# A change to a kernel

A Trainium2 kernel in raw Bass. Each change is traced through the code before it is run; then its result is given, and at the end why.

## The inputs

From the reference program:

~~~python
D_MODEL = 1024
BATCH = 1
SEQ = 1024
DEPTH = 1
DEC_BATCH = 8
DEC_SEQ = 16
PAST_LEN = 512
CHUNK = 64
QUERY_BLOCK = CHUNK
N_HEADS = 8
HEAD_DIM = 64
ATT_WIDTH = N_HEADS * HEAD_DIM
N_IDX_HEADS = 8
IDX_DIM = 64
MAX_TOPK = 256
D_RNN = D_MODEL
N_RNN_BLOCKS = 8
RNN_BLOCK = D_RNN // N_RNN_BLOCKS
CONV_WIDTH = 4
LRU_C = 8.0
N_GROUPS = 4
EXPERTS_PER_GROUP = 4
N_EXPERTS = N_GROUPS * EXPERTS_PER_GROUP
TOP_K_EXPERTS = 2
D_EXPERT = 256
ROPE_THETA = 10000.0
LN_EPS = 1e-5
DN_ALPHA = (2.0 * DEPTH) ** 0.25
DN_BETA = (8.0 * DEPTH) ** -0.25
SPLITS = (ATT_WIDTH, ATT_WIDTH, ATT_WIDTH, N_IDX_HEADS * IDX_DIM, IDX_DIM, N_IDX_HEADS,
          D_RNN, D_RNN, D_MODEL, D_MODEL)
D_IN_PROJ = int(sum(SPLITS))
SPLIT_POINTS = tuple(int(v) for v in np.cumsum(SPLITS)[:-1])
kernel_name = 'hybrid_dsa_rglru_hmoe_stream'
~~~

The reference program's inputs, by name, type and shape:

~~~text
x_prompt: float32 [1, 1024, 1024]
x_sample: float32 [8, 16, 1024]
cache_k: float32 [1, 8, 512, 8, 64]
cache_v: float32 [1, 8, 512, 8, 64]
cache_k_idx: float32 [1, 8, 512, 64]
state_conv: float32 [1, 8, 3, 1024]
state_h: float32 [1, 8, 1024]
w_in: float32 [1, 1024, 6216]
conv_w: float32 [1, 4, 1024]
conv_b: float32 [1, 1024]
w_rg_a: float32 [1, 8, 128, 128]
b_rg_a: float32 [1, 1024]
w_rg_x: float32 [1, 8, 128, 128]
b_rg_x: float32 [1, 1024]
lru_lambda: float32 [1, 1024]
w_branch_attn: float32 [1, 512, 1024]
w_branch_rnn: float32 [1, 1024, 1024]
w_out: float32 [1, 1024, 1024]
ln1_g: float32 [1, 1024]
ln1_b: float32 [1, 1024]
w_router_group: float32 [1, 1024, 4]
b_router_group: float32 [1, 4]
w_router_expert: float32 [1, 1024, 16]
b_router_expert: float32 [1, 16]
w_gate_up: float32 [1, 16, 1024, 512]
w_down: float32 [1, 16, 256, 1024]
ln2_g: float32 [1, 1024]
ln2_b: float32 [1, 1024]
~~~

## The kernel

This version passes the check below. Parts that the changes do not touch are left out, as marked.

~~~python
import numpy as np
import concourse.bass as bass
from concourse import mybir
D = 1024
KB = D // 128
PROMPT, BATCH_S, SEQ_S, PAST = 1024, 8, 16, 512
TP = PROMPT // 128
TOK = PROMPT + BATCH_S * SEQ_S
TT = TOK // 128
H, HD = 8, 64
CHUNK = 64
LS = PAST + SEQ_S
LK = PAST + 128
NSEL_P, NSEL_S = 256, LS // 4
RB, RC = 3, TOK // 3
E, DE = 16, 256
MS = 192
MR = MS // 2
MT_MAX = TOK // MS
GB, DB = 3, 3
ALPHA = 2.0 ** 0.25
EPS = 1e-5
BIG = 1e30
COL = dict(q=0, k=512, v=1024, qi=1536, ki=2048, xr=2120, gr=3144, ga=4168, gb=5192)
ZIN = 6216
CHUNKS = [("qi", 1536, 256), ("qi", 1792, 256), ("kw", 2048, 72), ("q", 0, 256), ("q", 256, 256),
          ("k", 512, 256), ("k", 768, 256), ("v", 1024, 256), ("v", 1280, 256)]
NCH = len(CHUNKS)
NV = 40
def host_constants():
    half = HD // 2
    freqs = (np.float32(10000.0) ** (-np.arange(half, dtype=np.float32) / np.float32(half))).astype(np.float32)
    pos = np.concatenate([np.arange(PROMPT), PAST + np.tile(np.arange(SEQ_S), BATCH_S)]).astype(np.float32)
# ... lines 34 to 42 left out
    misc = np.concatenate([ident, same_q, of_batch, np.tile(prio[None], (128, 1)), eps], axis=1)
# ... lines 44 to 46 left out
def build(nc, I, O):
    f32, f32r, bf16, i32 = mybir.dt.float32, mybir.dt.float32r, mybir.dt.bfloat16, mybir.dt.int32
    ALU, ACT, AX = mybir.AluOpType, mybir.ActivationFunctionType, mybir.AxisListType
    def sb(name, shape, at, dt=f32):
        return nc.alloc_sbuf_tensor_at(name, shape, dt, offset=at)
    sem_names = {}
    def sem(name):
        sem_names[name] = nc.alloc_semaphore(name)
        return sem_names[name]
    def wait(eng, s, v):
        if not isinstance(v, int) or v > 0:
            eng.wait_ge(s, v)
    A0 = 16512
    at = [A0]
    def small(name, shape, dt=f32, size=4):
        n = size
        for s in shape[1:]:
            n *= s
        t = sb(name, shape, at[0], dt)
        at[0] += (n + 31) // 32 * 32
        return t
    ROPE = small("rope", [128, TT, 128])
    MISC = small("misc", [128, 128 + 128 + 8 + 20 + 1])
    IDB = small("ident_bf16", [128, 128], bf16, 2)
    RBM = small("same_query_of_batch_bf16", [128, BATCH_S, 128], bf16, 2)
    JUNK = sb("compare_out", [128, 1024], at[0] - 2048, bf16)
    VEC = small("channel_vectors", [128, KB, NV])
    HB = small("half_gate_biases", [128, KB, 2])
    SPV = small("lru_rate", [128, KB, 8])
    WI = small("index_head_weights", [128, TT, H])
    RBIAS = small("router_bias", [128, 20])
    THR = small("threshold_bits", [128, 7], i32)
    CAND = small("candidate_bits", [128, 7], i32)
    KEEP = small("kept_bits", [128, 7], i32)
    CNT = small("counts", [128, 7])
    MX = small("row_max", [128, 8 * H + BATCH_S])
    NMX = small("minus_row_max", [128, 8 * H + BATCH_S])
    SUMS = small("row_sum", [128, 8 * H + BATCH_S])
    RSUM = small("inverse_row_sum", [128, 8 * H + BATCH_S])
    RTT = small("rope_tmp", [128, 256])
    A1 = at[0]
    IDENT = MISC[:, 0:128]
    SAMEQ = MISC[:, 128:256]
    OFB = MISC[:, 256:264]
    PRIO = MISC[:, 264:284]
# ... lines 92 to 98 left out
    END = 229344
    XH = sb("x_hi", [128, KB, TOK], XHo, f32r)
    XL = sb("x_lo", [128, KB, TOK], XLo, f32r)
    XIN = sb("x_in", [128, 3, D], R2)
    QT = sb("q_T", [128, 4, TOK], R2)
    KT = sb("k_T", [128, 4, TOK], R2 + 18432)
    QIT = sb("qi_T", [128, 4, TOK], R3)
    V = sb("v", [128, TT, 512], R3)
    KIT = sb("ki_T", [128, TOK], R4)
    QDB = sb("q_sample_pairs", [128, BATCH_S, 4, 32], R4)
# ... lines 109 to 113 left out
    SC = sb("scores", [128, o + LK], R5)
    BDEC = sb("mask_sample_bf16", [128, LK], R5 + 4 * (o + LK), bf16)
    B01 = sb("mask_tiles_0_1", [128, 256], R5 + 4 * (o + LK) + 2 * LK)
    WRAW = sb("w_raw", [128, 2, 4, 256], R6)
    WH = sb("w_hi", [128, 2, KB, 256], R6 + 8192, f32r)
    WL = sb("w_lo", [128, 2, KB, 256], R6 + 8192 + 16384, f32r)
    Z = sb("z", [128, 2, 256], R6 + 40960)
    ROT = sb("roped", [128, 2, 256], R6 + 43008)
    assert R6 + 45056 <= END, (R6 + 45056, END)
    b = R2
    RL = sb("relu_dots", [128, 4, 512], b)
    QDI = sb("qi_sample", [64, BATCH_S, H, SEQ_S], b + 8192)
    WQ = sb("w_query", [128, BATCH_S, 128], b + 12288)
    KIC = sb("ki_cache", [128, 2, 4, 64], b + 16384)
    KDI = sb("ki_cache_T", [64, 2, 512], b + 18432)
    RLD = sb("relu_dots_sample", [128, LK], b + 22528)
    QSEL = sb("wi_spread", [128, 128], b + 32256)
    WCOL = sb("wi_column", [128, BATCH_S], b + 25088)
    VIN = sb("vectors_in", [128, D], b + 25600)
    VTMP = sb("vec_tmp", [128, 10, KB], b + 30720)
    OWN = sb("own_new_keys", [128, 2, 128], b + 31232)
    AH = sb("attn_hi", [128, 4, TOK], R6, f32r)
    AL = sb("attn_lo", [128, 4, TOK], R2, f32r)
    P = sb("p", [128, 2, 1024], R6 + 18432)
    PT = sb("p_T", [128, 2, 1024], R6 + 18432 + 8192)
    ON = sb("attn_out", [128, 2, 512], R6 + 18432 + 16384)
    KC = sb("k_cache", [128, 4, 512], R2 + 36864)
    VC = sb("v_cache", [128, 2, 4, 512], R6 + 18432)
    KTD = sb("k_cache_T", [128, 4, 512], R2 + 36864 + 8192 - 0)
    PD = sb("p_sample", [128, LK], R6 + 18432 + 16384)
    PTD = sb("p_sample_T", [128, 5, 128], R6 + 18432 + 16384 + 2560)
    assert R6 + 18432 + 16384 + 5120 <= END
    RING = END - 12288 - 32
    RRAW = sb("ring_raw", [128, 2, 4, 128], RING)
    RHI = sb("ring_hi", [128, 2, 4, 128], RING + 4096, f32r)
    RLO = sb("ring_lo", [128, 2, 4, 128], RING + 8192, f32r)
    MERG = sb("merged", [128, KB, TOK], R2 + 18432)
    SG = sb("sigmoid", [128, TOK], A0)
    M2 = R2 + 18432 + 36864
    RNN = sb("rnn", [128, KB, TOK], M2)
    RNL = sb("rnn_lo", [128, KB, TOK], M2, f32r)
    W0 = M2 + 36864
    XP = sb("conv_in", [128, 3 + PROMPT + BATCH_S * 19], W0)
    ACC = sb("conv_acc", [128, 3 + PROMPT + BATCH_S * 19], W0 + 4736)
    TI = sb("gate_i", [128, TOK], W0 + 2 * 4736)
    SQ = sb("a_squared", [128, TOK], W0 + 2 * 4736 + 4608)
    assert W0 + 2 * 4736 + 2 * 4608 <= RING, (W0 + 2 * 4736 + 2 * 4608, RING)
    WRG = sb("w_rg", [128, 2, 128], W0 + 2 * 4736 + 2 * 4608)
    OUTC = sb("conv_and_h_out", [128, KB, 36], A1 - 1152)
    OUTR = sb("conv_and_h_rows", [36, D], R2 + 4608)
    XC = sb("conv_out", [128, TOK], R2)
    TA = sb("gate_a", [128, TOK], R2 + 4608)
    AA = sb("decay", [128, TOK], R2 + 9216)
    HH = sb("hidden", [128, TOK], R2 + 13824)
    RNH0 = sb("rnn_hi_0", [128, 4, TOK], R2, f32r)
    RNH1 = sb("rnn_hi_1", [128, 4, TOK], W0, f32r)
    MH = sb("merged_hi", [128, KB, TOK], XHo, f32r)
    ML = sb("merged_lo", [128, KB, TOK], R2 + 18432, f32r)
    YACC = sb("y", [128, TT, D], XLo)
    MT = sb("mix_T", [128, TOK], R2)
    X1T = sb("x1_T", [128, KB, TOK], R2 + 18432)
    LGT = sb("logits_T", [20, TOK], R2 + 8704)
    LNP = sb("ln_params", [128, 4, D], M2)
    C0 = M2 + 16384
    RLG = sb("router", [128, KB, 20], C0)
    LG = sb("logits", [128, TT, 20], C0 + 640)
# ... lines 180 to 182 left out
    BEFORE = sb("earlier_tokens", [128, 128], A0)
    ONES = sb("ones", [128, 128], A0 + 512)
    ST = sb("ln_stats", [128, TT, 54], A0 + 1024)
    SLOTF = sb("slot_f32", [128, 2, TT], A0 + 2976)
    SLOT = sb("slot", [128, 2, TT], A0 + 3072, i32)
    EOFF = sb("expert_offset", [128, 2, E], A0 + 3168)
    NMAXF = sb("largest_expert_f32", [128, 1], A0 + 3296)
    NMAX = sb("largest_expert", [128, 1], A0 + 3328, i32)
    M3 = C0 + 9216
    WG = [sb(f"w_gate_up_{i}", [128, KB, 2 * DE], a) for i, a in enumerate((M3, XHo, XHo + 16384))]
    WD = [sb(f"w_down_{i}", [128, 2, D], M3 + 16384 + 8192 * i) for i in range(DB)]
    assert M3 + 16384 + 8192 * DB <= END
    XG = sb("expert_rows", [MR, 2, 2, D], R2)
    XGT = sb("expert_rows_T", [128, 2, KB, MS], R2 + 18432)
    YE = sb("expert_out", [MR, 2, 2, D], R2 + 30720)
    HE = sb("expert_hidden", [128, 2, 2, MS], R2 + 47104)
    SE = sb("expert_silu", [128, 2, 2, MS], R2 + 50176)
    assert R2 + 50176 + 3072 <= M2
    ZERO = sb("zeros", [MR, D], W0 + 2 * 4736 + 4608)
    YG = sb("gathered_expert_out", [128, 4, 2, D], XHo)
    XS = nc.dram_tensor("x1_by_expert", (E * TOK, D), f32, kind="Internal").ap()
    YS = nc.dram_tensor("y_by_expert", (E * TOK, D), f32, kind="Internal").ap()
    XS_1, YS_1 = [a[0:E * MS, :].rearrange("(e h p) d -> e p h d", e=E, h=2) for a in (XS, YS)]
    XS_N, YS_N = [a[E * MS:, :].rearrange("(e j h p) d -> e j p h d", e=E, j=MT_MAX - 1, h=2) for a in (XS, YS)]
    WG_D = I["w_gate_up"].rearrange("e (k p) n -> e p k n", p=128)
    WD_D = I["w_down"].rearrange("e (k p) n -> e p k n", p=128)
    PS = nc.alloc_psum_tensor("psum", [128, 8, 512], f32)
# ... lines 210 to 219 left out
    s_ddot = sem("ddot")
    s_dexp = sem("dexp")
    s_dmax = sem("dmax")
    s_dot = sem("dot")
# ... lines 224 to 235 left out
    s_kdi = sem("kdi")
# ... lines 237 to 274 left out
    s_setup = sem("setup")
    s_sp = sem("sp")
# ... lines 277 to 280 left out
    s_vc = [sem(f"vc{i}") for i in range(2)]
    s_vec = sem("vec")
    s_vout = sem("vout")
    s_vps = sem("vps")
    s_wcol = sem("wcol")
    s_wl = sem("wl")
    s_wraw = [sem(f"wraw{i}") for i in range(2)]
    s_wrg = sem("wrg")
    s_x1 = sem("x1")
    s_xc = sem("xc")
    s_xh = sem("x_hi_ready")
    s_xin = [sem(f"xin{i}") for i in range(3)]
    s_xl = sem("x_lo_ready")
# ... lines 294 to 297 left out
    s_za = sem("za")
    s_zev = sem("zev")
    s_zt = sem("zt")
    s_ztev = sem("ztev")
# ... lines 302 to 338 left out
    s_ost = sem("overflow_out_stored")
    def w_cols(w, k0, nk, c0):
        return w.rearrange("(k p) n -> p k n", p=128)[:, k0:k0 + nk, c0:c0 + 128]
    pieces = []
# ... lines 343 to 357 left out
    NPIECE = len(pieces)
# ... lines 359 to 368 left out
    def bank_of(i, c):
        return PS[:, 3 * (i % 2) + c, 0:RC]
    def storing(gi):
        return CHUNKS[gi // TT][0] in ("k", "kw")
    def stores_before(gi, parity):
        return len([x for x in range(gi) if storing(x) and x % 2 == parity])
    def turned(gi):
        return len([x for x in range(gi + 1) if CHUNKS[x // TT][0] != "v"])
    NG = TT * NCH
    NTURN = turned(NG - 1)
    B_GI = 3 * TT
    UNITS = [(t, k0, min(512, 128 * (t + 1) - k0)) for t in range(2, TP) for k0 in range(0, 128 * (t + 1), 512)]
    DOTS = [(t, k0, n, h) for (t, k0, n) in UNITS for h in range(H)]
    ND = len(DOTS)
    XT0 = 2 * TT
    reader = {"ga": "act", "ba": "dve", "xr": "act", "gr": "act", "gb": "act", "br": "dve", "mx": "act"}
    def piece_done(p):
        i = max(i for i, b in enumerate(blocks) if b[2] <= p)
        if p == blocks[i][2] + blocks[i][3] - 1:
            return s_set, 3 * (i + 1)
        return s_rused, len([1 for _, _, p0, n in blocks for q in range(p0, p0 + n - 1) if q <= p])
    def reads_until(i, eng):
        return len([b for b in blocks[:i + 1] if reader[b[0]] == eng])
    def mm3(out, ah, al, bh, bl, first, last):
        nc.tensor.matmul(out, ah, bh, start=first, stop=False)
        nc.tensor.matmul(out, al, bh, start=False, stop=False)
        return nc.tensor.matmul(out, ah, bl, start=False, stop=last)
    def wk(name):
        return I["w_in"].rearrange("(k p) n -> p k n", p=128)
    def x_rows(t):
        return I["x_prompt"][128 * t:128 * t + 128, :] if t < TP else I["x_sample"]
    def overflowing(eng):
        return eng.value_load(NMAX[0:1, 0:1], min_val=0, max_val=TOK) > MS
    def route(dve, v, link):
        def bc(x, n):
            return x.unsqueeze(2).broadcast_to([128, TT, n])
        def first_max(x, mx, tmp, tm, hot, prio, n):
            link(v.tensor_reduce(mx, x, AX.X, ALU.max))
            link(v.tensor_tensor(tmp, x, bc(mx, n), ALU.is_equal))
            link(v.tensor_tensor(tmp, tmp, prio.unsqueeze(1).broadcast_to([128, TT, n]), ALU.mult))
            link(v.tensor_reduce(tm, tmp, AX.X, ALU.max))
            link(v.tensor_tensor(hot, tmp, bc(tm, n), ALU.is_equal))
        lg, le = LG[:, :, 0:4], LG[:, :, 4:20]
        first_max(lg, G1[:, 0, :], G4[:, 3, :, :], G1[:, 1, :], G4[:, 0, :, :], PRIO[:, 16:20], 4)
        v.tensor_tensor(G4[:, 1, :, :], lg, bc(G1[:, 0, :], 4), ALU.subtract).then_inc(s_rdif, 1)
        dve.wait_ge(s_rtx, 1)
        link(v.tensor_reduce(G1[:, 2, :], G4[:, 2, :, :], AX.X, ALU.add))
# ... lines 416 to 424 left out
        first_max(lm, G1[:, 8, :], G16[:, 3, :, :], G1[:, 7, :], G16[:, 4, :, :], PRIO[:, 0:16], 16)
        v.tensor_tensor(G1[:, 4, :], G1[:, 8, :], G1[:, 6, :], ALU.subtract).then_inc(s_rdif, 1)
        dve.wait_ge(s_rtx, 2)
        link(v.tensor_scalar(G1[:, 9, :], G1[:, 5, :], 1.0, None, ALU.add))
# ... lines 429 to 431 left out
        hot, before = (G16[:, 2, :, :], G16[:, 4, :, :]), G16[:, 6, :, :]
# ... lines 433 to 450 left out
    with nc.Block() as block:
        @block.sync
        def _(sp):
            sp.dma_start(MISC[:, :], I["c_misc"]).then_inc(s_misc, 16)
            rows = [("conv_w", 4), ("conv_b", 1), ("b_rg_a", 1), ("b_rg_x", 1),
                    ("lru_lambda", 1), ("state_conv", 24), ("state_h", 8)]
            for t in range(TT):
                wait(sp, s_xps, 2 * (t - 2))
                sp.dma_start(XIN[:, t % 3, :], x_rows(t)).then_inc(s_xin[t % 3], 16)
                if t == 2:
                    r = 0
                    for name, n in rows:
                        sp.dma_start(VIN[r:r + n, :], I[name]).then_inc(s_const, 16)
                        r += n
                    sp.dma_start(ROPE[:, :, :], I["c_rope"]).then_inc(s_const, 16)
                    sp.dma_start(RBIAS[:, 0:4], I["b_router_group"].broadcast_to([128, 4])).then_inc(s_const, 16)
                    sp.dma_start(RBIAS[:, 4:20], I["b_router_expert"].broadcast_to([128, 16])).then_inc(s_const, 16)
            def load_chunk(c):
                for half in range(2):
                    wait(sp, s_wl, 2 * (c - 1) + half + 1)
                    c0, w = CHUNKS[c][1:]
                    sp.dma_start(WRAW[:, half, :, 0:w],
                                 I["w_in"].rearrange("(k p) n -> p k n", p=128)[:, 4 * half:4 * half + 4, c0:c0 + w]
                                 ).then_inc(s_wraw[half], 16)
            load_chunk(0)
            load_chunk(1)
            for c, (name, c0, w) in enumerate(CHUNKS):
                if c >= 1 and c + 1 < NCH:
                    load_chunk(c + 1)
                if name == "kw":
                    sp.wait_ge(s_xl, XT0)
# ... lines 482 to 484 left out
                for t in range(TT):
                    gi = TT * c + t
                    if storing(gi):
# ... lines 488 to 491 left out
                        else:
                            dst = O["new_k_idx_prompt"][128 * t:128 * t + 128, :] if t < TP else O["new_k_idx_sample"]
                        sp.dma_start(dst, ROT[:, gi % 2, 0:(256 if name == "k" else 64)]).then_inc(s_kout[gi % 2], 16)
                if c == 3:
                    for b_ in range(2, BATCH_S):
# ... lines 497 to 502 left out
            for t in range(TT):
                sp.wait_ge(s_zev, TT * (NCH - 1) + t + 1)
                dst = O["new_v_prompt"][128 * t:128 * t + 128, :] if t < TP else O["new_v_sample"]
                sp.dma_start(dst, V[:, t, :]).then_inc(s_vout, 16)
            sp.wait_ge(s_vout, 16 * TT)
            sp.wait_ge(s_ot, TP)
# ... lines 509 to 599 left out
        def _(pool):
            g = nc.gpsimd
            step = [0]
            def link(ins):
                step[0] += 1
                ins.then_inc(s_pool, 1)
                pool.wait_ge(s_pool, step[0])
            def split_chunk(c):
                w = CHUNKS[c][2]
                for half in range(2):
                    pool.wait_ge(s_wraw[half], 16 * (c + 1))
                    wait(pool, s_za, TT * (c - 1))
                    ks = slice(4 * half, 4 * half + 4)
                    link(g.tensor_copy(WH[:, c % 2, ks, 0:w], WRAW[:, half, :, 0:w]))
                    g.tensor_tensor(WL[:, c % 2, ks, 0:w], WRAW[:, half, :, 0:w],
                                    WH[:, c % 2, ks, 0:w].bitcast(f32), ALU.subtract).then_inc(s_wl, 1)
            split_chunk(0)
            pool.wait_ge(s_xl, XT0)
            g.memset(WQ[:, :, :], 0.0).then_inc(s_setup, 1)
            for c, (name, c0, w) in enumerate(CHUNKS):
                if c + 1 < NCH:
                    split_chunk(c + 1)
                if name == "v":
                    continue
                nh = 1 if name == "kw" else 4
                for t in range(TT):
                    gi = TT * c + t
                    s = gi % 2
                    if gi == 0:
                        pool.wait_ge(s_const, 16 * 10)
                    pool.wait_ge(s_zev, gi + 1)
                    wait(pool, s_rot, gi)
                    wait(pool, s_zt, gi - 1)
                    if stores_before(gi, s):
                        pool.wait_ge(s_kout[s], 16 * stores_before(gi, s))
                    z = Z[:, s, 0:64 * nh].rearrange("p (h d) -> p h d", h=nh)
                    r = ROT[:, s, 0:64 * nh].rearrange("p (h d) -> p h d", h=nh)
# ... lines 637 to 645 left out
                    else:
                        g.tensor_tensor(r, r, tmp, ALU.add).then_inc(s_rot, 1)
            pool.wait_ge(s_dav, BATCH_S)
            g.memset(ZERO[:, :], 0.0).then_inc(s_zero, 1)
            for p_ in range(NPIECE):
                pool.wait_ge(s_rraw[p_ % 2], 16 * (p_ // 2 + 1))
                if p_ >= 2:
                    pool.wait_ge(*piece_done(p_ - 2))
                link(g.tensor_copy(RHI[:, p_ % 2, :, :], RRAW[:, p_ % 2, :, :]))
                g.tensor_tensor(RLO[:, p_ % 2, :, :], RRAW[:, p_ % 2, :, :],
                                RHI[:, p_ % 2, :, :].bitcast(f32), ALU.subtract).then_inc(s_rlo, 1)
            pool.wait_ge(s_slot, 1)
            with pool.If(overflowing(pool)):
                pool.wait_ge(s_st, 16 * 4)
                g.memset(XG[:, 0, 0, :], 0.0).then_inc(s_oz, 1)
                pool.wait_ge(s_of, 16 * E * (MT_MAX - 1) * 2)
            pool.wait_ge(s_fill, 16 * 2 * E)
            for t in range(TT):
                for c in range(2):
                    g.indirect_dma_start(XS, bass.IndirectOffsetOnAxis(SLOT[:, c, t:t + 1], 0), YACC[:, t, :], None
                                         ).then_inc(s_scat, 16)
            for i in range(2):
                pool.wait_ge(s_yst[i], 16 * (E // 2))
            def gather(ys):
                for t in range(TT):
                    wait(pool, s_comb, t - 3)
                    for c in range(2):
                        g.indirect_dma_start(YG[:, t % 4, c, :], None, ys,
                                             bass.IndirectOffsetOnAxis(SLOT[:, c, t:t + 1], 0)).then_inc(s_yg[t % 4], 16)
# ... lines 675 to 677 left out
            with pool.If(n_max > MS):
                pool.wait_ge(s_ost, 16 * E * (MT_MAX - 1))
                gather(YS)
        @block.tensor
        def _(pe):
# ... lines 683 to 698 left out
            pe.wait_ge(s_xl, XT0)
            pe.wait_ge(s_vec, 1)
            def transpose_group(gi):
                j = turned(gi)
                pe.wait_ge(s_rot, gi + 1)
                wait(pe, s_ztev, j - 2)
                for k in range(1 if CHUNKS[gi // TT][0] == "kw" else 2):
                    last = tr(PS[:, 4 + (j - 1) % 2, 128 * k:128 * k + 128], ROT[:, gi % 2, 128 * k:128 * k + 128], IDENT)
                last.then_inc(s_zt, 1)
            def indexer():
                pe.wait_ge(s_ztev, turned(B_GI - 1))
                for d, (t, k0, n, h) in enumerate(DOTS):
                    hp, r = h // 2, 64 * (h % 2)
                    wait(pe, s_relu, d - 3)
                    mm(PS[:, 4 + d % 4, 0:n], QIT[r:r + 64, hp, 128 * t:128 * t + 128],
                       KIT[r:r + 64, k0:k0 + n], start=True, stop=True).then_inc(s_dot, 1)
                pe.wait_ge(s_relu, ND)
                pe.wait_ge(s_wcol, 1)
                mm(PS[:, 4, 0:BATCH_S], QSEL[:, :], OFB, start=True, stop=True).then_inc(s_dps, 1)
                pe.wait_ge(s_wcol, 2)
                for b_ in range(BATCH_S):
                    pe.wait_ge(s_kic[b_ % 2], 16 * (b_ // 2 + 1))
                    wait(pe, s_kdi, b_)
                    for j in range(4):
                        last = tr(PS[0:64, 5, 128 * j:128 * j + 128], KIC[:, b_ % 2, j, :], IDENT)
                    last.then_inc(s_kit, 1)
                    pe.wait_ge(s_kdi, b_ + 1)
                    wait(pe, s_rld, b_)
                    q = QDI[:, b_, :, :].rearrange("d h q -> d (h q)")
                    mm(PS[:, 6, :], q, KDI[:, b_ % 2, :], start=True, stop=True)
                    mm(PS[:, 7, 0:128], q, KIT[0:64, PROMPT:TOK], start=True, stop=True).then_inc(s_ddot, 1)
                    pe.wait_ge(s_rld, b_ + 1)
                    mm(PS[:, 2, :], WQ[:, b_, :], RLD[:, 0:512], start=b_ == 0, stop=b_ == BATCH_S - 1)
                    mm(PS[:, 3, 0:128], WQ[:, b_, :], RLD[:, 512:LK], start=b_ == 0,
                       stop=b_ == BATCH_S - 1).then_inc(s_dacc, 1)
                pe.wait_ge(s_dsc, 1)
            for c, (name, c0, w) in enumerate(CHUNKS):
                pe.wait_ge(s_wl, 2 * (c + 1))
                for t in range(TT):
                    gi = TT * c + t
                    if gi == B_GI:
                        for g2 in (gi - 2, gi - 1):
                            transpose_group(g2)
                        indexer()
                    wait(pe, s_zev, gi - 3)
                    ts = slice(128 * t, 128 * t + 128)
                    for k in range(KB):
                        last = mm3(PS[:, gi % 4, 0:w], XH[:, k, ts], XL[:, k, ts], WH[:, c % 2, k, 0:w],
                                   WL[:, c % 2, k, 0:w], k == 0, k == KB - 1)
                    last.then_inc(s_za, 1)
                    if gi >= 2 and CHUNKS[(gi - 2) // TT][0] != "v" and not B_GI <= gi < B_GI + 2:
                        transpose_group(gi - 2)
            pe.wait_ge(s_ztev, NTURN)
            pe.wait_ge(s_zev, NG)
            for i in range(TP * H + 3):
# ... lines 754 to 790 left out
            for b_ in range(BATCH_S):
                pe.wait_ge(s_kc, 16 * (b_ + 1))
                for hp in range(4):
                    wait(pe, s_kctev, 4 * b_ + hp - 1)
                    for j in range(4):
                        last = tr(PS[:, 4 + hp % 2, 128 * j:128 * j + 128], KC[:, j, 128 * hp:128 * hp + 128], IDENT)
# ... lines 797 to 824 left out
            for i, (kind, n, p0, np_) in enumerate(blocks):
# ... lines 826 to 858 left out
                if kind == "gr":
                    pe.wait_ge(s_xc, n + 1)
                    pe.wait_ge(s_wrg, 32 * (n + 1))
                    for gt in range(2):
                        for c in range(RB):
                            j = 6 * n + 3 * gt + c
                            wait(pe, s_gate, j - 1)
                            mm(PS[:, 6 + j % 2, 0:RC], WRG[:, gt, :], XC[:, RC * c:RC * c + RC],
                               start=True, stop=True).then_inc(s_rg, 1)
                if kind == "mx":
                    for t in range(TT):
# ... lines 870 to 883 left out
            def router(c):
                pe.wait_ge(s_x1t, 6 * (c + 1))
                wait(pe, s_lgt, c - 1)
                for k in range(KB):
                    last = mm(PS[0:20, 4 + c % 2, 0:RC], RLG[:, k, :], X1T[:, k, RC * c:RC * c + RC],
                              start=k == 0, stop=k == KB - 1)
                last.then_inc(s_lgp, 1)
# ... lines 891 to 909 left out
            mm(PS[:, 5, 0:TT * E], ONES[:, :], G16[:, 6, :, :].rearrange("p t e -> p (t e)"), start=False, stop=True)
            mm(PS[:, 5, TT * E:TT * E + E], ONES[:, :], G16[:, 7, 0, :], start=True, stop=True).then_inc(s_pos, 1)
            def turn(e):
                pe.wait_ge(s_xgl[e % 2], 16 * (e // 2 + 1))
                for s in range(4):
                    wait(pe, s_xgt, 4 * e + s - 1)
                    for k in range(2):
                        for h in range(2):
                            c = MS * k + MR * h
                            last = tr(PS[:, 4 + s % 2, c:c + MR],
                                      XG[:, e % 2, h, 128 * (2 * s + k):128 * (2 * s + k) + 128], IDENT[0:MR, 0:MR])
                    last.then_inc(s_xt, 1)
            def gate_up(wg, xgt, bank):
                for m in range(4):
                    for k in range(KB):
                        last = mm(PS[:, bank + m // 2, MS * (m % 2):MS * (m % 2) + MS], wg[:, k, 128 * m:128 * m + 128],
                                  xgt[:, k, :], start=k == 0, stop=k == KB - 1)
                    yield m, last
# ... lines 928 to 971 left out
        def _(act):
            a_ = nc.scalar.activation
            step = [0]
            def link(ins):
                step[0] += 1
                ins.then_inc(s_act, 1)
                act.wait_ge(s_act, step[0])
            for i in range(XT0):
                act.wait_ge(s_xps, i + 1)
                t, hf = divmod(i, 2)
                a_(XH[:, 4 * hf:4 * hf + 4, 128 * t:128 * t + 128],
                   PS[:, i % 4, :].rearrange("p (k n) -> p k n", k=4), ACT.Copy).then_inc(s_xh, 1)
            act.wait_ge(s_vec, 1)
            lam = VEC[:, :, 7]
            link(a_(VTMP[:, 0, :], lam, ACT.Abs))
# ... lines 987 to 989 left out
            def store_turned(gi):
                c, t = divmod(gi, TT)
                name, c0, _ = CHUNKS[c]
                j = turned(gi)
                act.wait_ge(s_zt, j)
                ps = PS[:, 4 + (j - 1) % 2, :]
                ts = slice(128 * t, 128 * t + 128)
                if name == "kw":
                    a_(KIT[:, ts], ps[:, 0:128], ACT.Copy).then_inc(s_ztev, 1)
                    return
                hp0 = (c0 - COL[name]) // 128
                if t < TP or name == "k":
                    dst = {"q": QT, "k": KT, "qi": QIT}[name]
                    a_(dst[:, hp0:hp0 + 2, ts], ps[:, 0:256].rearrange("p (k n) -> p k n", k=2), ACT.Copy).then_inc(s_ztev, 1)
                    return
                for hp in range(2):
                    for r in range(2):
                        src = ps[64 * r:64 * r + 64, 128 * hp:128 * hp + 128].rearrange("p (b q) -> p b q", q=SEQ_S)
                        if name == "qi":
                            dst = QDI[:, :, 2 * (hp0 + hp) + r, :]
                        else:
                            dst = QDB[64 * r:64 * r + 64, :, hp0 + hp, SEQ_S * r:SEQ_S * r + SEQ_S]
                        last = a_(dst, src, ACT.Copy)
                last.then_inc(s_ztev, 1)
            def indexer():
                for d, (t, k0, n, h) in enumerate(DOTS):
                    act.wait_ge(s_dot, d + 1)
                    wait(act, s_sc, d - 3)
                    a_(RL[:, d % 4, 0:n], PS[:, 4 + d % 4, 0:n], ACT.Relu, scale=HD ** -0.5).then_inc(s_relu, 1)
                for b_ in range(BATCH_S):
                    act.wait_ge(s_kit, b_ + 1)
                    wait(act, s_ddot, b_ - 1)
                    a_(KDI[:, b_ % 2, :], PS[0:64, 5, :], ACT.Copy).then_inc(s_kdi, 1)
                    act.wait_ge(s_ddot, b_ + 1)
                    wait(act, s_dacc, b_)
                    a_(RLD[:, :], PS[:, 6:8, :].rearrange("p a b -> p (a b)")[:, 0:LK], ACT.Relu,
                       scale=HD ** -0.5).then_inc(s_rld, 1)
            act.wait_ge(s_xl, XT0)
            for gi in range(NG + 2):
                if gi == B_GI:
                    store_turned(gi - 2)
                    store_turned(gi - 1)
                    indexer()
                if gi < NG:
                    c, t = divmod(gi, TT)
                    name, c0, w = CHUNKS[c]
                    act.wait_ge(s_za, gi + 1)
                    ps = PS[:, gi % 4, :]
                    if name == "v":
                        if c == NCH - 2 and t == 0:
                            act.wait_ge(s_dacc, BATCH_S)
                        a_(V[:, t, c0 - COL["v"]:c0 - COL["v"] + 256], ps[:, 0:256], ACT.Copy).then_inc(s_zev, 1)
                    else:
                        wait(act, s_rot, gi - 1)
                        if name == "kw":
                            a_(WI[:, t, :], ps[:, 64:72], ACT.Copy, scale=H ** -0.5)
                            a_(Z[:, gi % 2, 0:64], ps[:, 0:64], ACT.Copy).then_inc(s_zev, 1)
                        else:
                            a_(Z[:, gi % 2, :], ps[:, 0:256], ACT.Copy).then_inc(s_zev, 1)
                if gi == B_GI:
                    act.wait_ge(s_sc, ND)
# ... lines 1051 to 1057 left out
            for i in range(TP * H + 3):
# ... lines 1059 to 1066 left out
                if 1 <= i <= TP * H and (i - 1) % 2 == 0:
# ... lines 1068 to 1070 left out
                    wait(act, s_av, a - 1)
                    a_(PT[:, 0, 0:n], PS[:, 4:6, :].rearrange("p a b -> p (a b)")[:, 0:n], ACT.Copy).then_inc(s_ptev[0], 1)
                if i % H == 2 and i > H:
                    t = i // H - 1
                    act.wait_ge(s_ot, t + 1)
                    a_(AH[:, :, 128 * t:128 * t + 128], PS[:, 7, :].rearrange("p (k n) -> p k n", k=4),
                       ACT.Copy).then_inc(s_ah, 1)
            for b_ in range(BATCH_S):
                for hp in range(4):
                    act.wait_ge(s_kct, 4 * b_ + hp + 1)
                    if hp == 0:
                        wait(act, s_dqk, b_)
                    a_(KTD[:, hp, :], PS[:, 4 + hp % 2, :], ACT.Copy).then_inc(s_kctev, 1)
                a = TP * H + b_
                act.wait_ge(s_dmax, b_ + 1)
# ... lines 1086 to 1091 left out
                a_(PTD[:, :, :], PS[:, 2:4, :].rearrange("p a b -> p (a b)")[:, 0:LK].rearrange("p (k n) -> p k n", k=5),
                   ACT.Copy).then_inc(s_dptev, 1)
                act.wait_ge(s_dav, b_ + 1)
                for r in range(2):
# ... lines 1096 to 1101 left out
            for i, (kind, n, p0, np_) in enumerate(blocks):
                if reader[kind] == "act":
                    for c in range(RB):
# ... lines 1105 to 1107 left out
                        if kind in ("ga", "gb"):
                            if c == 0:
                                wait(act, s_vblk, n if kind == "ga" else KB + n)
                            last = a_(SG[:, cs], ps, ACT.Sigmoid)
                        elif kind == "gr":
# ... lines 1113 to 1141 left out
                if kind == "gr":
# ... lines 1143 to 1159 left out
                    if n == KB - 1:
                        for k in range(KB):
# ... lines 1162 to 1164 left out
                            dst = (RNH0 if k < 4 else RNH1)[:, k % 4, :]
                            a_(dst, RNN[:, k, :], ACT.Copy).then_inc(s_rh, 1)
                if kind == "gb" and n == KB - 1:
                    for k in range(KB):
                        act.wait_ge(s_vblk, 2 * KB - (KB - 1 - k))
                        if k == 0:
                            act.wait_ge(s_set, 3 * i + 3)
                        a_(MH[:, k, :], MERG[:, k, :], ACT.Copy).then_inc(s_mhi, 1)
                if kind == "mx" and n == KB - 1:
                    act.wait_ge(s_oc, 1)
                    for hf in range(2):
                        a_(OUTR[:, 512 * hf:512 * hf + 512], PS[0:36, 6 + hf, :], ACT.Copy).then_inc(s_or, 1)
                    act.wait_ge(s_var, 1)
                    a_(ST[:, :, 50:51], ST[:, :, 49:50], ACT.Sqrt, bias=MISC[:, 284:285]).then_inc(s_std, 1)
            def store_logits(c):
                act.wait_ge(s_lgp, c + 1)
                a_(LGT[:, RC * c:RC * c + RC], PS[0:20, 4 + c % 2, 0:RC], ACT.Copy).then_inc(s_lgt, 1)
            for j in range(2 * TT):
                t, hf = divmod(j, 2)
                act.wait_ge(s_x1p, j + 1)
                a_(X1T[:, 4 * hf:4 * hf + 4, 128 * t:128 * t + 128],
                   PS[:, j % 4, :].rearrange("p (k n) -> p k n", k=4), ACT.Copy).then_inc(s_x1t, 1)
                if j in (9, 15):
                    store_logits(j // 6 - 1)
# ... lines 1189 to 1194 left out
            def store_turned_rows(e):
                for s in range(4):
                    act.wait_ge(s_xt, 4 * e + s + 1)
                    if s == 0:
                        wait(act, s_gu, e - 1)
                    a_(XGT[:, e % 2, 2 * s:2 * s + 2, :], PS[:, 4 + s % 2, 0:2 * MS].rearrange("p (k n) -> p k n", k=2),
                       ACT.Copy).then_inc(s_xgt, 1)
            store_turned_rows(0)
            for e in range(E):
# ... lines 1204 to 1209 left out
                if e < TT:
                    if e == 0:
                        act.wait_ge(s_scat, 16 * 2 * TT)
                    a_(YACC[:, e, :], YACC[:, e, :], ACT.Copy, scale=ALPHA).then_inc(s_alpha, 1)
            with act.If(overflowing(act)):
                with act.Fori(0, E * (MT_MAX - 1)) as tile:
# ... lines 1216 to 1226 left out
        def _(dve):
            v = nc.vector
            step = [0]
            def link(ins):
                step[0] += 1
                ins.then_inc(s_dve, 1)
                dve.wait_ge(s_dve, step[0])
            for i in range(XT0):
# ... lines 1235 to 1237 left out
                v.tensor_tensor(XL[:, ks, ts], PS[:, i % 4, :].rearrange("p (k n) -> p k n", k=4),
                                XH[:, ks, ts].bitcast(f32), ALU.subtract).then_inc(s_xl, 1)
            dve.wait_ge(s_vps, 1)
            v.tensor_copy(VEC[:, :, :], PS[:, 4, 0:KB * NV].rearrange("p (k n) -> p k n", k=KB)).then_inc(s_vec, 1)
            dve.wait_ge(s_vec, 1)
            v.tensor_scalar(HB[:, :, :], VEC[:, :, 5:7], 0.5, None, ALU.mult)
            T_ = lambda j: VTMP[:, j, :]
# ... lines 1245 to 1258 left out
            v.tensor_scalar(SPV[:, :, 0], T_(6), -4.0, None, ALU.mult)
            v.tensor_scalar(SPV[:, :, 1], T_(6), 4.0, None, ALU.mult)
            link(v.tensor_copy(IDB[:, :], IDENT))
            v.memset(B01[64:128, :], 0.0)
            v.memset(B01[0:64, 0:192], 0.0)
            v.memset(B01[0:64, 192:256], -BIG)
            for d, (t, k0, n, h) in enumerate(DOTS):
                dve.wait_ge(s_relu, d + 1)
                if d == 0:
                    dve.wait_ge(s_zev, B_GI)
                sc = SC[:, SOFF[t] + k0:SOFF[t] + k0 + n]
                if h == 0:
                    v.tensor_scalar(sc, RL[:, d % 4, 0:n], WI[:, t, 0:1], None, ALU.mult).then_inc(s_sc, 1)
                else:
                    dve.wait_ge(s_sc, d)
                    v.scalar_tensor_tensor(sc, RL[:, d % 4, 0:n], WI[:, t, h:h + 1], sc, ALU.mult, ALU.add).then_inc(s_sc, 1)
            dve.wait_ge(s_sc, ND)
# ... lines 1276 to 1278 left out
            v.tensor_tensor(QSEL[:, :].rearrange("p (h q) -> p h q", h=H), SAMEQ.rearrange("p (h q) -> p h q", h=H),
                            WI[:, TP, :].unsqueeze(2).broadcast_to([128, H, SEQ_S]), ALU.mult).then_inc(s_wcol, 1)
            dve.wait_ge(s_dps, 1)
            link(v.tensor_copy(WCOL[:, :], PS[:, 4, 0:BATCH_S]))
            dve.wait_ge(s_setup, 1)
            for b_ in range(BATCH_S):
                cs = slice(SEQ_S * b_, SEQ_S * b_ + SEQ_S)
# ... lines 1286 to 1299 left out
            def count():
                for j, (t, o_, n, c0_) in enumerate(tiles):
                    link(v.tensor_scalar(JUNK[:, 0:n], SC[:, o_:o_ + n], CAND[:, j:j + 1].bitcast(f32), c0_, ALU.is_ge,
                                         ALU.add, accum_out=CNT[:, j:j + 1]))
# ... lines 1304 to 1325 left out
            for i in range(TP * H + 3):
# ... lines 1327 to 1351 left out
                if i % H == 2 and i > H:
                    t = i // H - 1
                    dve.wait_ge(s_ah, t + 1)
                    v.tensor_tensor(AL[:, :, 128 * t:128 * t + 128], PS[:, 7, :].rearrange("p (k n) -> p k n", k=4),
                                    AH[:, :, 128 * t:128 * t + 128].bitcast(f32), ALU.subtract).then_inc(s_al, 1)
            for b_ in range(BATCH_S):
                a = TP * H + b_
# ... lines 1359 to 1370 left out
            for i, (kind, n, p0, np_) in enumerate(blocks):
# ... lines 1372 to 1379 left out
                if kind == "br":
# ... lines 1381 to 1388 left out
                    if n == KB - 1:
                        for k in range(KB):
                            dve.wait_ge(s_mhi, k + 1)
                            v.tensor_tensor(ML[:, k, :], MERG[:, k, :], MH[:, k, :].bitcast(f32), ALU.subtract).then_inc(s_msp, 1)
                if kind == "ba" and n == KB - 1:
                    v.memset(XP[:, 0:3], 0.0).then_inc(s_xp0, 1)
# ... lines 1395 to 1434 left out
                    def block_stats(j):
                        n_, t_ = divmod(j, TT)
                        dve.wait_ge(s_mix, j + 1)
                        return v.bn_stats(ST[:, t_, 6 * n_:6 * n_ + 6], YACC[:, t_, 128 * n_:128 * n_ + 128])
# ... lines 1439 to 1506 left out
_DEPTH_FREE = {
# ... lines 1508 to 1514 left out
_OUTPUTS = [
# ... lines 1516 to 1522 left out
def kernel(**inputs):
# ... lines 1524 to 1526 left out
    arrays, I, O = {}, {}, {}
    data = {k: np.ascontiguousarray(np.asarray(inputs[k]).reshape(s)) for k, s in _DEPTH_FREE.items()}
    data.update(host_constants())
    for name, a in data.items():
        arrays["in_" + name] = a
        I[name] = nc.dram_tensor("in_" + name, a.shape, mybir.dt.from_np(a.dtype), kind="ExternalInput").ap()
    for name, shape, _ in _OUTPUTS:
        O[name] = nc.dram_tensor("out_" + name, shape, mybir.dt.float32, kind="ExternalOutput").ap()
# ... lines 1535 to 1538 left out
~~~

## The check

Each version is built for the chip and then run in the instruction-level simulator with its race detector on. The run must end, and the outputs must be finite and agree with the reference within bounds. A version can fail by a data race, a semaphore race, a deadlock, NaN or inf, wrong values, a read of memory that it has not written, or a refusal by the build. The simulator fills memory that was never written with NaN and refuses most reads of bytes that still belong to an earlier tile.

## Change 1, to the kernel above

~~~diff
--- before.py
+++ after.py
@@ -122,14 +122,15 @@
     assert R6 + 45056 <= END, (R6 + 45056, END)
     b = R2
     RL = sb("relu_dots", [128, 4, 512], b)
-    QDI = sb("qi_sample", [64, BATCH_S, H, SEQ_S], b + 8192)
+    QDI = sb("qi_sample", [128, BATCH_S, H, SEQ_S], b + 8192)
     WQ = sb("w_query", [128, BATCH_S, 128], b + 12288)
     KIC = sb("ki_cache", [128, 2, 4, 64], b + 16384)
-    KDI = sb("ki_cache_T", [64, 2, 512], b + 18432)
+    KDI = sb("ki_cache_T", [128, 2, 512], b + 18432)
     RLD = sb("relu_dots_sample", [128, LK], b + 22528)
     QSEL = sb("wi_spread", [128, 128], b + 32256)
     WCOL = sb("wi_column", [128, BATCH_S], b + 25088)
     VIN = sb("vectors_in", [128, D], b + 25600)
+    KIZ = sb("ki_T_below", [128, TOK], b + 25600)
     VTMP = sb("vec_tmp", [128, 10, KB], b + 30720)
     OWN = sb("own_new_keys", [128, 2, 128], b + 31232)
     AH = sb("attn_hi", [128, 4, TOK], R6, f32r)
@@ -284,6 +285,7 @@
     s_vps = sem("vps")
     s_wcol = sem("wcol")
     s_wl = sem("wl")
+    s_wh = sem("wh")
     s_wraw = [sem(f"wraw{i}") for i in range(2)]
     s_wrg = sem("wrg")
     s_x1 = sem("x1")
@@ -381,6 +383,7 @@
     DOTS = [(t, k0, n, h) for (t, k0, n) in UNITS for h in range(H)]
     ND = len(DOTS)
     XT0 = 2 * TT
+    DVE_SPLITS = 4
     reader = {"ga": "act", "ba": "dve", "xr": "act", "gr": "act", "gb": "act", "br": "dve", "mx": "act"}
     def piece_done(p):
         i = max(i for i, b in enumerate(blocks) if b[2] <= p)
@@ -454,10 +457,18 @@
             sp.dma_start(MISC[:, :], I["c_misc"]).then_inc(s_misc, 16)
             rows = [("conv_w", 4), ("conv_b", 1), ("b_rg_a", 1), ("b_rg_x", 1),
                     ("lru_lambda", 1), ("state_conv", 24), ("state_h", 8)]
+            def load_chunk(c):
+                for half in range(2):
+                    wait(sp, s_wl, 2 * (c - 1) + half + 1)
+                    c0, w = CHUNKS[c][1:]
+                    sp.dma_start(WRAW[:, half, :, 0:w],
+                                 I["w_in"].rearrange("(k p) n -> p k n", p=128)[:, 4 * half:4 * half + 4, c0:c0 + w]
+                                 ).then_inc(s_wraw[half], 16)
             for t in range(TT):
                 wait(sp, s_xps, 2 * (t - 2))
                 sp.dma_start(XIN[:, t % 3, :], x_rows(t)).then_inc(s_xin[t % 3], 16)
                 if t == 2:
+                    load_chunk(0)
                     r = 0
                     for name, n in rows:
                         sp.dma_start(VIN[r:r + n, :], I[name]).then_inc(s_const, 16)
@@ -465,14 +476,6 @@
                     sp.dma_start(ROPE[:, :, :], I["c_rope"]).then_inc(s_const, 16)
                     sp.dma_start(RBIAS[:, 0:4], I["b_router_group"].broadcast_to([128, 4])).then_inc(s_const, 16)
                     sp.dma_start(RBIAS[:, 4:20], I["b_router_expert"].broadcast_to([128, 16])).then_inc(s_const, 16)
-            def load_chunk(c):
-                for half in range(2):
-                    wait(sp, s_wl, 2 * (c - 1) + half + 1)
-                    c0, w = CHUNKS[c][1:]
-                    sp.dma_start(WRAW[:, half, :, 0:w],
-                                 I["w_in"].rearrange("(k p) n -> p k n", p=128)[:, 4 * half:4 * half + 4, c0:c0 + w]
-                                 ).then_inc(s_wraw[half], 16)
-            load_chunk(0)
             load_chunk(1)
             for c, (name, c0, w) in enumerate(CHUNKS):
                 if c >= 1 and c + 1 < NCH:
@@ -604,21 +607,21 @@
                 step[0] += 1
                 ins.then_inc(s_pool, 1)
                 pool.wait_ge(s_pool, step[0])
-            def split_chunk(c):
+            def low_chunk(c):
                 w = CHUNKS[c][2]
                 for half in range(2):
-                    pool.wait_ge(s_wraw[half], 16 * (c + 1))
-                    wait(pool, s_za, TT * (c - 1))
+                    pool.wait_ge(s_wh, 2 * c + half + 1)
                     ks = slice(4 * half, 4 * half + 4)
-                    link(g.tensor_copy(WH[:, c % 2, ks, 0:w], WRAW[:, half, :, 0:w]))
                     g.tensor_tensor(WL[:, c % 2, ks, 0:w], WRAW[:, half, :, 0:w],
                                     WH[:, c % 2, ks, 0:w].bitcast(f32), ALU.subtract).then_inc(s_wl, 1)
-            split_chunk(0)
             pool.wait_ge(s_xl, XT0)
+            pool.wait_ge(s_vec, 1)
+            for half in (QDI[64:128, :, :, :], KDI[64:128, :, :], KIT[64:128, :], KIZ[0:64, :]):
+                link(g.memset(half, 0.0))
             g.memset(WQ[:, :, :], 0.0).then_inc(s_setup, 1)
             for c, (name, c0, w) in enumerate(CHUNKS):
-                if c + 1 < NCH:
-                    split_chunk(c + 1)
+                if DVE_SPLITS <= c + 1 < NCH:
+                    low_chunk(c + 1)
                 if name == "v":
                     continue
                 nh = 1 if name == "kw" else 4
@@ -707,11 +710,11 @@
                 last.then_inc(s_zt, 1)
             def indexer():
                 pe.wait_ge(s_ztev, turned(B_GI - 1))
+                pe.wait_ge(s_setup, 1)
                 for d, (t, k0, n, h) in enumerate(DOTS):
-                    hp, r = h // 2, 64 * (h % 2)
                     wait(pe, s_relu, d - 3)
-                    mm(PS[:, 4 + d % 4, 0:n], QIT[r:r + 64, hp, 128 * t:128 * t + 128],
-                       KIT[r:r + 64, k0:k0 + n], start=True, stop=True).then_inc(s_dot, 1)
+                    mm(PS[:, 4 + d % 4, 0:n], QIT[:, h // 2, 128 * t:128 * t + 128],
+                       (KIZ if h % 2 else KIT)[:, k0:k0 + n], start=True, stop=True).then_inc(s_dot, 1)
                 pe.wait_ge(s_relu, ND)
                 pe.wait_ge(s_wcol, 1)
                 mm(PS[:, 4, 0:BATCH_S], QSEL[:, :], OFB, start=True, stop=True).then_inc(s_dps, 1)
@@ -726,20 +729,21 @@
                     wait(pe, s_rld, b_)
                     q = QDI[:, b_, :, :].rearrange("d h q -> d (h q)")
                     mm(PS[:, 6, :], q, KDI[:, b_ % 2, :], start=True, stop=True)
-                    mm(PS[:, 7, 0:128], q, KIT[0:64, PROMPT:TOK], start=True, stop=True).then_inc(s_ddot, 1)
+                    mm(PS[:, 7, 0:128], q, KIT[:, PROMPT:TOK], start=True, stop=True).then_inc(s_ddot, 1)
                     pe.wait_ge(s_rld, b_ + 1)
                     mm(PS[:, 2, :], WQ[:, b_, :], RLD[:, 0:512], start=b_ == 0, stop=b_ == BATCH_S - 1)
                     mm(PS[:, 3, 0:128], WQ[:, b_, :], RLD[:, 512:LK], start=b_ == 0,
                        stop=b_ == BATCH_S - 1).then_inc(s_dacc, 1)
                 pe.wait_ge(s_dsc, 1)
             for c, (name, c0, w) in enumerate(CHUNKS):
-                pe.wait_ge(s_wl, 2 * (c + 1))
                 for t in range(TT):
                     gi = TT * c + t
                     if gi == B_GI:
                         for g2 in (gi - 2, gi - 1):
                             transpose_group(g2)
                         indexer()
+                    if t == 0:
+                        pe.wait_ge(s_wl, 2 * (c + 1))
                     wait(pe, s_zev, gi - 3)
                     ts = slice(128 * t, 128 * t + 128)
                     for k in range(KB):
@@ -976,7 +980,14 @@
                 step[0] += 1
                 ins.then_inc(s_act, 1)
                 act.wait_ge(s_act, step[0])
+            def high_chunk(c, half):
+                w, ks = CHUNKS[c][2], slice(4 * half, 4 * half + 4)
+                act.wait_ge(s_wraw[half], 16 * (c + 1))
+                wait(act, s_za, TT * (c - 1))
+                a_(WH[:, c % 2, ks, 0:w], WRAW[:, half, :, 0:w], ACT.Copy).then_inc(s_wh, 1)
             for i in range(XT0):
+                if i in (8, 12):
+                    high_chunk(0, (i - 8) // 4)
                 act.wait_ge(s_xps, i + 1)
                 t, hf = divmod(i, 2)
                 a_(XH[:, 4 * hf:4 * hf + 4, 128 * t:128 * t + 128],
@@ -995,7 +1006,8 @@
                 ps = PS[:, 4 + (j - 1) % 2, :]
                 ts = slice(128 * t, 128 * t + 128)
                 if name == "kw":
-                    a_(KIT[:, ts], ps[:, 0:128], ACT.Copy).then_inc(s_ztev, 1)
+                    a_(KIT[0:64, ts], ps[0:64, 0:128], ACT.Copy)
+                    a_(KIZ[64:128, ts], ps[64:128, 0:128], ACT.Copy).then_inc(s_ztev, 1)
                     return
                 hp0 = (c0 - COL[name]) // 128
                 if t < TP or name == "k":
@@ -1006,7 +1018,7 @@
                     for r in range(2):
                         src = ps[64 * r:64 * r + 64, 128 * hp:128 * hp + 128].rearrange("p (b q) -> p b q", q=SEQ_S)
                         if name == "qi":
-                            dst = QDI[:, :, 2 * (hp0 + hp) + r, :]
+                            dst = QDI[0:64, :, 2 * (hp0 + hp) + r, :]
                         else:
                             dst = QDB[64 * r:64 * r + 64, :, hp0 + hp, SEQ_S * r:SEQ_S * r + SEQ_S]
                         last = a_(dst, src, ACT.Copy)
@@ -1019,7 +1031,7 @@
                 for b_ in range(BATCH_S):
                     act.wait_ge(s_kit, b_ + 1)
                     wait(act, s_ddot, b_ - 1)
-                    a_(KDI[:, b_ % 2, :], PS[0:64, 5, :], ACT.Copy).then_inc(s_kdi, 1)
+                    a_(KDI[0:64, b_ % 2, :], PS[0:64, 5, :], ACT.Copy).then_inc(s_kdi, 1)
                     act.wait_ge(s_ddot, b_ + 1)
                     wait(act, s_dacc, b_)
                     a_(RLD[:, :], PS[:, 6:8, :].rearrange("p a b -> p (a b)")[:, 0:LK], ACT.Relu,
@@ -1033,6 +1045,8 @@
                 if gi < NG:
                     c, t = divmod(gi, TT)
                     name, c0, w = CHUNKS[c]
+                    if t in (0, 3) and c + 1 < NCH:
+                        high_chunk(c + 1, t // 3)
                     act.wait_ge(s_za, gi + 1)
                     ps = PS[:, gi % 4, :]
                     if name == "v":
@@ -1262,10 +1276,21 @@
             v.memset(B01[64:128, :], 0.0)
             v.memset(B01[0:64, 0:192], 0.0)
             v.memset(B01[0:64, 192:256], -BIG)
+            def low_chunk(c):
+                w = CHUNKS[c][2]
+                for half in range(2):
+                    ks = slice(4 * half, 4 * half + 4)
+                    dve.wait_ge(s_wh, 2 * c + half + 1)
+                    v.tensor_tensor(WL[:, c % 2, ks, 0:w], WRAW[:, half, :, 0:w], WH[:, c % 2, ks, 0:w].bitcast(f32),
+                                    ALU.subtract).then_inc(s_wl, 1)
+            for c in range(DVE_SPLITS - 1):
+                low_chunk(c)
             for d, (t, k0, n, h) in enumerate(DOTS):
                 dve.wait_ge(s_relu, d + 1)
                 if d == 0:
                     dve.wait_ge(s_zev, B_GI)
+                if d == 8:
+                    low_chunk(DVE_SPLITS - 1)
                 sc = SC[:, SOFF[t] + k0:SOFF[t] + k0 + n]
                 if h == 0:
                     v.tensor_scalar(sc, RL[:, d % 4, 0:n], WI[:, t, 0:1], None, ALU.mult).then_inc(s_sc, 1)
~~~

### Trace

1. The hunks in order.
 - Layout: QDI and KDI grow from 64 to 128 partitions at the same offsets. KIZ, [128, 1152] f32, is new at b + 25600.
 - Names: semaphore s_wh and constant DVE_SPLITS = 4.
 - SP: load_chunk moves up, and chunk 0 is loaded at t == 2 of the XIN loop.
 - Pool: split_chunk becomes low_chunk (WL only, waits on s_wh). Four memsets are added behind a new wait on s_vec, and low_chunk runs only for chunks 4 to 8.
 - PE: indexer waits on s_setup and contracts over 128 partitions with KIT or KIZ. The s_wl wait moves to t == 0, after the indexer.
 - ACT: high_chunk writes WH and increments s_wh, at i = 8 and 12, then at t = 0 and 3 of each chunk. The kw store splits between KIT[0:64] and KIZ[64:128]. QDI and KDI writes name 0:64.
 - DVE: low_chunk for chunks 0, 1 and 2 before the dots, and for chunk 3 at d == 8.

2. Does KIZ collide with a neighbour? It takes 1152 * 4 = 4608 bytes, b + 25600 to b + 30208. WCOL ends at b + 25120 and VTMP starts at b + 30720, so only VIN (b + 25600 to b + 29696) overlaps among the nearby names. VIN is the source of VEC. `v.tensor_copy(VEC[:, :, :], PS[:, 4, ...` follows `dve.wait_ge(s_vps, 1)` and gives s_vec. The PE code that reads VIN is left out, but s_vps is its hand-off. Pool waits `s_vec` before the KIZ memset and ACT waits it before its kw stores. KT, which also covers those bytes, is written from chunk 5, after the indexer. No conflict shows.

3. Are all 128 contraction rows written before the indexer? KIT[64:128], KIZ[0:64], QDI[64:128] and KDI[64:128] are zeroed by Pool, each linked, before the WQ memset that gives s_setup; PE waits `s_setup, 1`. Those memsets also wait for s_xl at 18, so XIN, which shares bytes with QDI, has been consumed. KIT[0:64] and KIZ[64:128] come from all nine kw stores, and PE waits `s_ztev, turned(B_GI - 1)` = 27. For even h the zero half of KIT removes the upper head of QIT[:, h // 2]; for odd h KIZ removes the lower one. The former code already read KIT rows 64 to 127 as keys for odd heads, so the transposed lower half carries them. The sample product adds zero times zero. The values agree.

4. Legality: the new memsets start at partitions 0 and 64 in SBUF. The ACT copies read PSUM partitions 64:128 into 64:128 of SBUF. The DVE subtracts take WRAW and WH, both from partition 0, so the Trainium skill's (VectorE page) hang over two SBUF inputs in different quadrants does not arise. Nothing here is refused.

5. Start-up: can the first chunks stall? load_chunk(0) waits on -1 and 0, that is, not at all, and is issued after XIN tile 2. ACT at i = 8 and 12 raises s_wh to 1 and 2. DVE low_chunk(0) needs 1 and 2 and raises s_wl to 2, which releases load_chunk(1) and PE chunk 0. ACT at gi = 0 and 3 writes chunk 1 (s_wh 3, 4). DVE low_chunk(1) follows and raises s_wl to 4. At gi = 9 and 12 chunk 2 brings s_wh to 6, and DVE raises s_wl to 6. Pool does no splitting here, so its rotations proceed. This part runs.

6. Middle: ACT at gi = 18 and 21 writes chunk 3, s_wh 8. DVE reaches low_chunk(3) at d == 8, after s_relu reaches 9. PE enters the indexer at gi = 27 before waiting for s_wl 8, so moving that wait inside t == 0 is what lets d = 8 be reached. s_wl gets to 8, and SP's load_chunk(4), waiting on 7 and 8, is released. No cycle.

7. Pool's first is for chunk 4 and needs s_wh 9. ACT gives that at gi = 27, after its indexer, which waits s_ddot; PE's products come after s_wcol, which DVE increments behind low_chunk(3) on its queue. The Trainium skill states in its PSUM page that VectorE's queue is strict FIFO. The eight DVE increments stand ahead of it.

8. Now chunk 4, the first that Pool splits. At c = 3 Pool runs `if DVE_SPLITS <= c + 1 < NCH:` with 4, calls low_chunk(4), and only afterwards starts its t loop for gi = 27. Half 0 waits s_wh >= 2*4 + 0 + 1 = 9, half 1 waits s_wh >= 10. ACT supplies 9 at gi = 27 (t = 0). When does ACT supply 10? `if t in (0, 3)`: at t = 3, gi = 30.

9. What must ACT pass between gi = 27 and gi = 30? Chunk 3 is "q", so the non-"v" branch holds `wait(act, s_rot, gi - 1)`.
 - gi = 27 needs s_rot >= 26, met by chunk 2.
 - gi = 28 needs s_rot >= 27, met: Pool has rotated gi = 0 to 26.
 - gi = 29 needs s_rot >= 28, the rotation of gi = 27.
 
 s_rot is raised once per group by Pool's rotation (`wait(pool, s_rot, gi)` confirms the count). Pool's rotation of gi = 27 stands behind low_chunk(4) half 1, which waits for s_wh 10. ACT's tenth increment stands behind its wait at gi = 29.

10. Is there any escape? s_wh is incremented only in high_chunk, in ACT's fixed order, and both halves of low_chunk are issued before the t loop. The lines left out of the rotation (637 to 645) lie after low_chunk, so they cannot run early. Chunks 1 to 3 escaped because DVE, not Pool, waited for the second half. The old split_chunk waited on s_wraw and s_za of an earlier chunk, never on ACT's later groups. So the cycle Pool (s_wh 10) to ACT (s_rot 28) to Pool is closed on every schedule.

11. Remaining places: WL reuse is covered, since s_wh follows ACT's s_za wait, and WRAW reuse is covered by s_wl. No earlier fault appears in the printed lines. KIZ over VIN and the split s_wl owners are closed by s_vec and the indexer chain. The certain fault is the Pool and ACT cycle at chunk 4, with PE and the other engines then waiting behind it. The forecast is a deadlock.

Verdict before the run: it deadlocks (chance of passing: 3 in 100).

### Result

The version deadlocked.

~~~text
DeadlockException: Deadlock detected!
simulate(): machine quiescent with 12 timeline(s) still parked — deadlock:
  Core 0: PL waits for ACT, ACT waits for PL.
  The program has branches, so an instruction said to be still to come may never run.
  Core 0: PL is stuck at I-1165 (TensorTensor, kernel.py:615): wh (Sem182) is 9 and must be >= 10. ACT I-12453 (Activation, kernel.py:987) would add 1, but comes 3 instructions after I-12448, where ACT is stuck; 8 more instructions would add to it.
  Core 0: ACT is stuck at I-12448 (Activation, kernel.py:1062): rot (Sem162) is 27 and must be >= 28. PL I-1174 (TensorTensor, kernel.py:650) would add 1, but comes 6 instructions after I-1165, where PL is stuck; 35 more instructions would add to it.
  Core 0: PE is stuck at I-3457 (EventSemaphore, just before kernel.py:709): rot (Sem162) is 27 and must be >= 28. PL I-1174 (TensorTensor, kernel.py:650) w
~~~

## Trying a fix

Steps 8 to 10 found this cycle. PL's message has wh at 9, needing 10, in low_chunk(4); ACT's has rot at 27, needing 28, at gi = 29, before t = 3. Both halves must precede ACT's current-chunk rotation waits; issuing them at t = 0 cures chunks 4 to 8.

~~~diff
--- before.py
+++ after.py
@@ -1046,6 +1046,7 @@
                     c, t = divmod(gi, TT)
                     name, c0, w = CHUNKS[c]
-                    if t in (0, 3) and c + 1 < NCH:
-                        high_chunk(c + 1, t // 3)
+                    if t == 0 and c + 1 < NCH:
+                        for half in range(2):
+                            high_chunk(c + 1, half)
                     act.wait_ge(s_za, gi + 1)
                     ps = PS[:, gi % 4, :]
~~~

ACT now raises s_wh to 10 at gi = 27, needing only s_za 27 and the second WRAW load, which SP releases at s_wl 8. Pool then reaches its rotations. Later chunk boundaries need only rotations of earlier chunks, so no return path appears, and no space or count changes. The risk is a fault hidden until now, such as KIZ sharing VIN's bytes or wrong values after the indexer. Chance of passing: 85 in 100.

The patched version passed the check.

The run confirms that the deadlock is gone and the outputs pass; the patched version was not run on a chip. The patch cures the fault but gives up the staggering of the halves, also for chunks 1 to 3. Two phrases need care. "Both halves must precede ACT's current-chunk rotation waits" holds only where Pool issues both halves of `low_chunk` before its t loop, and there only for the waits that need a rotation of the current chunk, the first of which is at gi = 29. By the printed lines, half 1 at t = 1 or t = 2 would do too (neither was run), since gi = 28 needs only 27 and `high_chunk` stands ahead of the rotation wait of its own group. "cures chunks 4 to 8" is too wide: chunk 8 had no cycle, as chunk 7 is "v", without rotation waits.

## Why change 1 failed

The deciding rule, from the code and the message, is a circular wait between two in-order streams: a consumer must not wait for an increment that its producer can reach only after the consumer's own later work. The first kernel's `split_chunk` was protected because it waited on s_wraw and s_za, never on a later ACT group. The Trainium skill (PSUM page) calls the ScalarE and GpSimdE queues strict FIFO, and its page on debugging hangs lists unsatisfiable semaphore waits as a cause, so a chip would hang too (not run).

The trace in hindsight. The forecast of a deadlock was right. Steps 8 to 10 decided it. The recount agrees further: nine s_wh increments remain of 18 (the named one and 8 more), and 36 s_rot increments remain of 63 (the named one and 35 more).

Steps 2 and 3 rested partly on left-out lines: the PE reader of VIN, and the rotation that fills the lower half of the transposed keys. The failing run stops in the groups of chunk 3, at the split of chunk 4, past the indexer. The patched version keeps KIZ, the zeroed halves and the moved s_wl wait, so its pass supports steps 2 to 4, 6 and 7. It changes when ACT gives the second half in chunks 1 to 3, so for the timing in step 5, and for gi = 21 in step 6, the support is the failing run, which got past those chunks. The trace named no second fault, and none showed.

To carry over. When work is split so that one engine produces halves at fixed points of its loop, check at which loop index each half is produced, and whether the consumer's wait for the later half stands ahead of an increment that the producer needs to reach that index.
